# A change to a kernel

A Trainium2 kernel in raw Bass for eight cores. Each change is traced through the code before it is run; then its result is given, and at the end why.

## The inputs

From the reference program:

~~~python
D_MODEL = 1024
BATCH = 16
SEQ = 256
DEPTH = 1
DEC_BATCH = 8
DEC_SEQ = 1024
PAST_LEN = 512
GRID_W = 64
N_DIFF_HEADS = 6
DIFF_HEAD_DIM = 64
DIFF_V_DIM = 2 * DIFF_HEAD_DIM
N_FOURIER_HEADS = 4
FOURIER_HEAD_DIM = 64
D_FOURIER = N_FOURIER_HEADS * FOURIER_HEAD_DIM
D_ATTN = N_DIFF_HEADS * DIFF_V_DIM
D_MIX = D_FOURIER + D_ATTN
D_QK = N_DIFF_HEADS * 2 * DIFF_HEAD_DIM
D_IN = D_FOURIER + 2 * D_QK + D_ATTN
D_FF = 2816
CONV_W = 3
ROPE_THETA = 10000.0
EPS = 1e-6
Q_BLOCK = 128
def setup_inputs(seed: int = 0) -> dict:
    key = jax.random.key(seed)
    ks = jax.random.split(key, 26)
    f32 = jnp.float32
    def nrm(k, shape, s):
        return jax.random.normal(k, shape, f32) * s
    return {
        'x_prompt': nrm(ks[0], (BATCH, SEQ, D_MODEL), 1.0),
        'x_sample': nrm(ks[1], (DEC_BATCH, DEC_SEQ, D_MODEL), 1.0),
        'cache_k': nrm(ks[2], (DEC_BATCH, DEPTH, N_DIFF_HEADS, PAST_LEN, 2, DIFF_HEAD_DIM), 1.0),
        'cache_v': nrm(ks[3], (DEC_BATCH, DEPTH, N_DIFF_HEADS, PAST_LEN, DIFF_V_DIM), 1.0),
        'c': nrm(ks[4], (DEC_BATCH, D_MODEL), 1.0),
        'c_ctx': nrm(ks[5], (D_MODEL,), 1.0),
        'norm1_g': 1.0 + nrm(ks[6], (DEPTH, D_MODEL), 0.02),
        'norm2_g': 1.0 + nrm(ks[7], (DEPTH, D_MODEL), 0.02),
        'w_ada': nrm(ks[8], (DEPTH, D_MODEL, 6 * D_MODEL), 0.5 * D_MODEL ** -0.5),
        'b_ada': nrm(ks[9], (DEPTH, 6 * D_MODEL), 0.02),
        'w_in': nrm(ks[10], (DEPTH, D_MODEL, D_IN), D_MODEL ** -0.5),
        'q_norm_g': 1.0 + nrm(ks[11], (DEPTH, DIFF_HEAD_DIM), 0.02),
        'k_norm_g': 1.0 + nrm(ks[12], (DEPTH, DIFF_HEAD_DIM), 0.02),
        'lam_q1': nrm(ks[13], (DEPTH, DIFF_HEAD_DIM), 0.1),
        'lam_k1': nrm(ks[14], (DEPTH, DIFF_HEAD_DIM), 0.1),
        'lam_q2': nrm(ks[15], (DEPTH, DIFF_HEAD_DIM), 0.1),
        'lam_k2': nrm(ks[16], (DEPTH, DIFF_HEAD_DIM), 0.1),
        'subln_g': 1.0 + nrm(ks[17], (DEPTH, DIFF_V_DIM), 0.02),
        'w_out': nrm(ks[18], (DEPTH, D_MIX, D_MODEL), D_MIX ** -0.5),
        'w_gate': nrm(ks[19], (DEPTH, D_MODEL, D_FF), D_MODEL ** -0.5),
        'w_up': nrm(ks[20], (DEPTH, D_MODEL, D_FF), D_MODEL ** -0.5),
        'conv_w': nrm(ks[21], (DEPTH, CONV_W, D_FF), CONV_W ** -0.5),
        'conv_b': nrm(ks[22], (DEPTH, D_FF), 0.02),
        'w_down': nrm(ks[23], (DEPTH, D_FF, D_MODEL), D_FF ** -0.5),
    }
~~~

## The kernel

This version passes the check below. Parts that the changes do not touch are left out, as marked.

~~~python
import numpy as np
import ml_dtypes
import concourse.bass as bass
import concourse.mybir as mybir
from concourse.bass_utils import run_bass_kernel_spmd
from contextlib import ExitStack
F32 = mybir.dt.float32
BF16 = mybir.dt.bfloat16
AF = mybir.ActivationFunctionType
ALU = mybir.AluOpType
D = 1024
H = 6
DFF = 2816
NFC = DFF // 128
EPS = 1e-6
LAM_INIT = 0.8 - 0.6 * 1.0
NCORES = 8
NTOK = 1536
NV = 171
V_BADA, V_N1, V_N2, V_CS, V_CC, V_CW, V_CB, V_QG, V_KG, V_SG = 0, 48, 56, 64, 72, 80, 146, 168, 169, 170
def build_nc():
    nc = bass.Bass("TRN2", target_bir_lowering=False)
    def din(name, shape, dt=F32):
        return nc.dram_tensor(name, list(shape), dt, kind="ExternalInput").ap()
    def dout(name, shape, dt=F32):
        return nc.dram_tensor(name, list(shape), dt, kind="ExternalOutput").ap()
# ... lines 27 to 46 left out
    with es:
        def sb(name, shape, dt=F32):
            return es.enter_context(nc.sbuf_tensor(name, list(shape), dt))
        def sem(name):
            return es.enter_context(nc.semaphore(name))
        ps_all = es.enter_context(nc.psum_tensor("ps_all", [128, 4096], F32))
        def bank(i, n=512, off=0):
            return ps_all[:, i * 512 + off: i * 512 + off + n]
# ... lines 55 to 61 left out
        lam_t = sb("lam_t", [128, 8])
        epsc = sb("epsc", [128, 1])
        tmp16 = sb("tmp16", [128, 3, 16])
        dftc = sb("dftc", [128, 1026], BF16)[:]
# ... lines 66 to 69 left out
        ARENA_BYTES = R0 + 131456
        arena = sb("arena", [128, ARENA_BYTES // 4])
        def carve(off, shape, dt=F32):
            n = 1
            for s_ in shape[1:]:
                n *= s_
            if dt == F32:
                assert off + 4 * n <= ARENA_BYTES
                ap = arena[:, off // 4: off // 4 + n]
            else:
                assert off + 2 * n <= ARENA_BYTES
                ap = arena[:, off // 4: off // 4 + n // 2].bitcast(BF16)
            if len(shape) == 3:
                ap = ap.rearrange("p (a b) -> p a b", a=shape[1])
            elif len(shape) == 4:
                ap = ap.rearrange("p (a b c) -> p a b c", a=shape[1], b=shape[2])
            return ap
# ... lines 87 to 105 left out
        bS = carve(R0 + 110880, [128, 512])
        win_slots = [carve(o_, [128, 8, 512], BF16) for o_ in (R0 + 61728, R0 + 69920, R0 + 78112, 0, 8192)]
        sq_r = [carve(R0 + 86304 + i * 1024, [128, 512], BF16) for i in range(2)]
        qnb_r = [carve(R0 + 88352 + i * 1024, [128, 512], BF16) for i in range(2)]
        ln_r = [carve(R0 + 90400 + i * 2048, [128, 512]) for i in range(2)]
        qn_r = [carve(R0 + 94496 + i * 2048, [128, 512]) for i in range(2)]
        t1_r = [carve(R0 + 98592 + i * 2048, [128, 512]) for i in range(2)]
        t2_b = carve(R0 + 129408, [128, 512])
        ropeT = carve(R0 + 102688, [128, 2, 1024])
        cosT, sinT = ropeT[:, 0, :], ropeT[:, 1, :]
        vst_r = [carve(R0 + 113024 + i * 3072, [128, 768]) for i in range(2)]
        kst_r = [carve(R0 + 119168 + i * 2048, [128, 512]) for i in range(2)]
        kT_cache = carve(R0 + 123264, [128, 6, 512], BF16)
        V_cache = carve(R0 + 61728, [128, 4, 6, 130], BF16)
        NE = 8
        E_r = [carve(R0 + 67968 + i * 2048, [128, 2, 512], BF16) for i in range(NE)]
        oS = R0 + 67968 + NE * 2048
        OS = [carve(oS + i * 4128, [128, 8, 129]) for i in range(2)]
        wsq = [carve(oS + i * 4128, [128, 4, 128]) for i in range(2)]
        oS += 2 * 4128
        w_r = [carve(oS + i * 2048, [128, 4, 128]) for i in range(2)]
        oS += 2 * 2048
        on_r = [carve(oS + i * 1024, [128, 4, 128], BF16) for i in range(2)]
        oS += 2 * 1024
        rz = [carve(oS + i * 128, [128, 8]) for i in range(2)]
        rho = [carve(oS + i * 128 + 32, [128, 4]) for i in range(2)]
        rsq = [carve(oS + i * 128 + 48, [128, 4]) for i in range(2)]
        ssq = [carve(oS + i * 128 + 64, [128, 4]) for i in range(2)]
        vv = [carve(oS + i * 128 + 80, [128, 4]) for i in range(2)]
        rs = [carve(oS + i * 128 + 96, [128, 4]) for i in range(2)]
        tsc = [carve(oS + i * 128 + 112, [128, 4]) for i in range(2)]
        oS += 256
        xn2e = carve(oS, [128, 512])
        oS += 2048
        rstd2 = [carve(oS, [128, 512]), carve(R0 + 129408, [128, 512]), carve(R0 + 34080, [128, 512])]
        oS += 2048
        assert oS <= R0 + 104736
        wout = carve(R0 + 104736, [128, 8, D], BF16)
        wa1 = [carve(R0 + o_, [128, 8, 256], BF16) for o_ in (104736, 108832, 113024, 117120)]
        NX = 3
        wgx = [carve(R0 + 12480 + f * 4096, [128, 8, 128], BF16) for f in range(NX)]
        wux = [carve(R0 + 12480 + f * 4096 + 2048, [128, 8, 128], BF16) for f in range(NX)]
        sq2e = [carve(R0 + o_, [128, 512], BF16) for o_ in [24768 + k * 1024 for k in range(6)] + [121120, 122144]]
        sq2 = [carve(R0 + 31008 + i * 1024, [128, 512], BF16) for i in range(3)]
        xn2 = [carve(R0 + 36128 + i * 2048, [128, 512]) for i in range(3)]
        uT = carve(R0, [128, NFC, NTOK], BF16)
        NGU = 6
        t1x_r = [carve(R0 + 42272 + i * 2048, [128, 512]) for i in range(3)]
        t1f = [carve(R0 + 67584 + i * 6144, [128, NTOK]) for i in range(2)]
        wg_r = [carve(R0 + 79872 + i * 4096, [128, 8, 128], BF16) for i in range(NGU)]
        wu_r = [carve(R0 + 79872 + i * 4096 + 2048, [128, 8, 128], BF16) for i in range(NGU)]
        wd_off = [104448, 110080, 115712, 121344, 79872 + 4096, 79872 + 9728, 79872 + 15360, 104448]
        wd = [carve(R0 + o_, [128, NFC, 128], BF16) for o_ in wd_off]
        neglam = lam_t[:, 5:6]
        sgs = lam_t[:, 6:7]
        d_vec, d_cbf, d_lamb = [sem("d_" + n) for n in ("vec", "cbf", "lamb")]
        d_x = [[sem("d_x%d_%d" % (i, q)) for q in range(4)] for i in range(3)]
        d_wa0 = [sem("d_wa0_%d" % i) for i in range(8)]
        d_wa1 = [sem("d_wa1_%d" % i) for i in range(4)]
        d_win = [sem("d_win%d" % i) for i in range(5)]
        d_win0b, d_win1b = sem("d_win0b"), sem("d_win1b")
# ... lines 167 to 189 left out
        f_rz, f_rho, f_rsq, f_w, f_sq = sem("f_rz"), sem("f_rho"), sem("f_rsq"), sem("f_w"), sem("f_sq")
        f_ss, f_vv, f_ln, f_rs, f_t = sem("f_ss"), sem("f_vv"), sem("f_ln"), sem("f_rs"), sem("f_t")
        f_on, f_tr, f_ok = sem("f_on"), sem("f_tr"), sem("f_ok")
        op_mm, x1_ok, sq2_ok, ss2_mm = sem("op_mm"), sem("x1_ok"), sem("sq2_ok"), sem("ss2_mm")
# ... lines 194 to 203 left out
        NU = len(order)
        xf_no = [sum(1 for m, b in order[:u] if m < 2) for u in range(NU)]
        qk_no = [sum(1 for m, b in order[:u] if m >= 2) for u in range(NU)]
        rope_no = [sum(1 for m, b in order[:u] if m >= 2 and b < 2) for u in range(NU)]
        def unit(t):
            return order[t] + (t,) if 0 <= t < NU else (0, 0, -1)
        def is_qk(t):
            return 0 <= t < NU and order[t][0] >= 2
        def is_rope(t):
            return is_qk(t) and order[t][1] < 2
        def last_unit(g):
            return max(u for u in range(NU) if order[u][0] // 4 == g)
        def kst_unit(hh):
            return order.index((8 + hh, 2))
        pj_banks = (2, 4, 0, 1)
        first_unit = [min(u for u in range(NU) if order[u][1] == b) for b in n1_blocks]
        h_dve = [(0, 2, 3, 5, 6), (0, 2, 3, 5, 6), tuple(range(8))]
        h_act = [(1, 4, 7), (1, 4, 7), ()]
        def h_count(parts, i, k):
            return sum(len(p) for p in parts[:i]) + sum(1 for c_ in parts[i] if c_ <= k)
        def ss1_bank(i):
            return (0, 1, 6)[i]
        sq1_at = [(2, 0, 5), (2, 1, 6), (2, 2, 7), (2, 3, 7)]
        rstd1_at = {8: 2}
        xn1_at = {8: (2, 0, 1), 9: (2, 1, 2), 10: (2, 2, 3), 11: (2, 3, 4)}
        T_UH, T_U, T_POS, T_PR = 18, 19, (24, 26), 28
        T_V = (16, 17, 18, 23, 25, 27, 30, 32, 34, 36, 39, 42)
        T_END = NU + 2
        v_order = (8, 9, 0, 1, 10, 11) + tuple(range(2, 8))
        v_no = [v_order.index(i) for i in range(12)]
        f2 = [(fc, p_) for p_ in range(2) for fc in range(2)]
        groups = []
        for hh in range(H):
            groups.append(("p", hh, 1024))
            groups.append(("s", hh, 0))
        for hh in range(H):
            groups.append(("s", hh, 512))
        NG = len(groups)
        aun = []
        for gi, (kind, hh, q0) in enumerate(groups):
            nt = 12 if kind == "s" else 2
            for ti in range(nt):
                aun.append((gi, ti, ti == 0, ti == nt - 1))
        NA = len(aun)
        NP = NA // 2
        pairs = [(0, 1), (2, 3)]
        p_end = [max(u for u in range(NA) if aun[u][0] == g) // 2 + 1 for g in range(NG)]
        p_last = max(g for g in range(NG) if groups[g][0] == "p")
        q0_last = max(g for g in range(NG) if groups[g][2] == 0)
        handover = set(p + 1 for p in p_end)
        ln_at = [min(2 * p_end[g] + 8, NA - 1) for g in range(NG)]
        def slot(p):
            return (p, 0 if p in handover else 1)
        ada_at = [slot(p) for p in (5, 8, 9, 10, 14, 15, 16, 18, 21, 22, 23, 25, 28, 29, 30, 32)]
        tr_at = [slot(p_end[g] + 5) for g in range(q0_last)] + [(49, 0), (55, 0), (61, 0), (67, 0), (73, 0), (78, 1)]
        op_at = [[(p, 1 if p == first and first != 43 else slot(p)[1]) for p in (first, first + 1, first + 2)]
                 for first in (43, 46, 49, 52, 55, 58, 61, 64)]
        ss_at = [(69, 1), (70, 1), (71, 1)]
        b7_users = [u for t_, u in sorted(
            [(ada_at[n], ("ada", n)) for n in range(16)] + [(tr_at[g], ("tr", g)) for g in range(NG - 1)]
            + [(op_at[j][0], ("op", j)) for j in range(8)] + [(ss_at[0], ("ss", 0))])]
        b7_users.append(("tr", NG - 1))
        b7_before = {b7_users[i]: b7_users[i - 1] for i in range(1, len(b7_users))}
        def done(at):
            return at[0] + (0.9 if at[1] else 0.4)
        blocks = (2, 0, 1)
        u_p = max(u for u in range(NA) if groups[aun[u][0]][0] == "p")
        def combine_key(g):
            return p_end[g] + (1.57 if p_end[g] + 1 in p_end else 0.6)
        fin_order = sorted([(p_end[g] + 0.55, "ev", g) for g in range(NG)]
                           + [(combine_key(g), "w", g) for g in range(NG)]
                           + [(p_end[g] + 3.3, "ss", g) for g in range(NG - 1)]
                           + [(p_end[g] + 4.75, "on", g) for g in range(NG - 1)]
                           + [(done(tr_at[g]), "mix", g) for g in range(NG - 1)]
                           + [(done(ada_at[n]), "ada", n) for n in range(16)]
                           + [(done(ada_at[15]) + 0.05, "g2", 0)]
                           + [(done(op_at[j][2]), "x1", j) for j in range(8)]
                           + [(ss_at[2][0] + 1.7 + 0.8 * k, "h2", k) for k in range(8)])
        pool_order = sorted([(combine_key(g) + 0.9, "sq", g) for g in range(NG)]
                            + [(done(ada_at[n - 4]) + 0.02, "wa", n) for n in range(4, 16)]
                            + [(done(ada_at[15]) + 0.02, "wout", 0)]
                            + [(p_end[p_last] + 1 + f, "gux", f) for f in range(NX)])
        def k_tile(g, ti, p_):
            kind, hh, q0 = groups[g]
            if kind == "p":
                return kT_p[:, hh, 256 * p_ + ti * 128: 256 * p_ + (ti + 1) * 128]
            if ti >= 8:
                return kT_cache[:, hh, (ti - 8) * 128:(ti - 7) * 128]
            return kT_s[:, hh, ti * 128:(ti + 1) * 128]
        def q_cols(g, c0, n):
            kind, hh, q0 = groups[g]
            if kind == "p":
                return qT_p[:, hh, c0:c0 + n]
            return qT_s[:, hh, q0 + c0:q0 + c0 + n]
        def v_tile(g, ti, qb):
            kind, hh, q0 = groups[g]
            if kind == "p":
                return V_own[:, 8 + 2 * (qb // 2) + ti, hh, 0:129]
            if ti >= 8:
                return V_cache[:, ti - 8, hh, 0:129]
            return V_own[:, ti, hh, 0:129]
        def o_region(r):
            o0 = (4 + r // 3) * 512 + (r % 3) * 129
            return ps_all[:, o0:o0 + 129]
        def mixed(k, b):
            return (foT[:, k] if k < 2 else mixT[:, k])[:, b * 512:(b + 1) * 512]
        def ffn_bank(f, i):
            return (6 * f + i) % 8
        def tail_bank(i, m):
            return (0, 1, 2)[m % 3] if i == 1 else (4, 5, 6)[m % 3]
        def early_bank(f, i):
            return ((2, 5), (0, 3), (1, 4))[f][i]
        def done_g(f):
            return 3 * f - min(f, NX)
        def done_cv(f):
            return 4 * f - 2 * min(f, NX)
        def nblk(f):
            return 2 if f < NX else 3
        def wg(f):
            return wgx[f] if f < NX else wg_r[(f - NX) % NGU]
        def wu(f):
            return wux[f] if f < NX else wu_r[(f - NX) % NGU]
        def down_bank(j):
            return (6 * NFC + j) % 8
        def t1x(f):
            return t1x_r[f]
        def halves(ap, a, e):
            return ap.rearrange("p (s t) -> p s t", s=2)[:, :, a:e]
        def taps(ap, a, e):
            return ap[:, 1024:1536].rearrange("p (s t) -> p s t", s=2)[:, :, a:e]
        def pe_program(h):
            def ada_part(j, slots, landed, bk):
                for qq in range(4):
                    h.wait_ge(landed[qq], 16)
                    for c2 in range(2):
                        c = 2 * qq + c2
                        for k in range(8):
                            ins = h.matmul(bank(bk, 2, 2 * c), slots[qq][:, k, c2 * 128:(c2 + 1) * 128], sT[:, k, :], start=(k == 0), stop=(k == 7))
                    ins.then_inc(ada_mm, 1)
            def sumsq1(i, q):
                if i == 2:
                    h.wait_ge(ada_ev, 2)
                h.wait_ge(sq1_ok, 4 * i + q + 1)
                for k in (2 * q, 2 * q + 1):
                    ins = h.matmul(bank(ss1_bank(i)), ones_bf, sq1[:, k, :], start=(k == 0), stop=(k == 7))
                ins.then_inc(ss1_mm, 1)
# ... lines 350 to 356 left out
            def project(u):
                m, b = order[u]
                g, mc = m // 4, m % 4
                h.wait_ge(d_win[g], 16)
                if g == 0 and mc < 2:
                    h.wait_ge(d_win0b, 16)
                if g == 1 and mc >= 2:
                    h.wait_ge(d_win1b, 16)
                if u == 0:
                    h.wait_ge(ln1_ok, 2)
                if u >= 4 and order[u - 4][0] < 2:
                    h.wait_ge(xf_cp, xf_no[u - 4] + 1)
                if u >= 4 and order[u - 4][0] >= 2:
                    h.wait_ge(qn_ok, qk_no[u - 4] + 1)
                for k in range(8):
# ... lines 372 to 380 left out
            def mean_square(u):
                v = qk_no[u]
                h.wait_ge(sq_ok, v + 1)
                if v > 0:
                    h.wait_ge(ln_ok, v)
                h.matmul(bank(3), blk64, sq_r[v % 2], start=True, stop=True).then_inc(ms_mm, 1)
            def rotate(u):
                w = rope_no[u]
                h.wait_ge(cast_ok, w + 1)
                if w > 0:
                    h.wait_ge(t2_ok, w)
                h.matmul(bank(5), perm, qnb_r[w % 2], start=True, stop=True).then_inc(rot_mm, 1)
            def fourier_halves():
                h.wait_ge(d_dftc, 16)
                h.wait_ge(xf_cp, 6)
                h.wait_ge(xh_ok, 2)
                h.wait_ge(xr_ok, 1)
                h.wait_ge(v_eva, 2)
                for fc in range(2):
                    ins = h.matmul(ps_all[0:1, 6 * 512 + fc * 128:6 * 512 + fc * 128 + 128], xh[:, fc:fc + 1], dftc[:, 0:128], start=True, stop=True)
                ins.then_inc(uh_mm, 1)
            def fourier_channels(i):
# ... lines 403 to 405 left out
                if i == 1:
                    h.wait_ge(v_evd, 3)
                if i >= 2 and i % 2 == 0:
                    h.wait_ge(fu_eva, i // 2)
                if i >= 2 and i % 2 == 1:
                    h.wait_ge(fu_evd, i // 2)
                for fc in range(2):
# ... lines 413 to 433 left out
            def fourier_prompt(n):
# ... lines 435 to 444 left out
                for jl in range(2):
                    for cs in range(2):
                        ins = h.matmul(bank(6 + n % 2, 256), u_tok[:, 4 + 2 * p_ + jl, fc * 256 + cs * 128: fc * 256 + cs * 128 + 128],
                                       dftp[:, jl, cs * 256: cs * 256 + 256], start=(jl == 0 and cs == 0), stop=(jl == 1 and cs == 1))
                ins.then_inc(f2_mm, 1)
            def values(n):
# ... lines 451 to 474 left out
            for t in range(T_END):
                if t < NU:
                    project(t)
                if t >= NU and t in T_V:
                    values(T_V.index(t))
                for i, q, t_ in sq1_at:
# ... lines 481 to 493 left out
                if T_PR <= t < T_PR + 2:
                    fourier_prompt(2 * (t - T_PR))
                    fourier_prompt(2 * (t - T_PR) + 1)
                if t < NU and t in T_V:
                    values(T_V.index(t))
            def bank7_free(user):
                kind, n = b7_before.get(user, ("none", 0))
                if kind == "tr":
                    h.wait_ge(f_ok, n + 1)
                if kind == "ada":
                    h.wait_ge(ada_ev, 2 + n + 1)
                if kind == "op":
                    h.wait_ge(x1_ok, n + 1)
                if kind == "ss":
                    h.wait_ge(ln2_ok, n + 1)
            def ada_quarter(n):
                bank7_free(("ada", n))
                h.wait_ge(d_wa1[n % 4], 16 * (n // 4 + 1))
                for c2 in range(2):
                    for k in range(8):
                        ins = h.matmul(bank(7, 2, 2 * c2), wa1[n % 4][:, k, c2 * 128:(c2 + 1) * 128], sT[:, k, :], start=(k == 0), stop=(k == 7))
                ins.then_inc(ada_mm, 1)
            def out_proj(j, part):
                b, m = 2, j
                if part == 0:
                    bank7_free(("op", j))
                    h.wait_ge(f_ok, p_last + 1)
                    h.wait_ge(d_wout, 16)
                for k in ((0, 1, 2), (3, 4, 5), (6, 7))[part]:
                    ins = h.matmul(bank(7), wout[:, k, m * 128:(m + 1) * 128], mixed(k, b), start=(k == 0), stop=(k == 7))
                if part == 2:
                    ins.then_inc(op_mm, 1)
            def sumsq2_all(part):
                if part == 0:
                    bank7_free(("ss", 0))
                    h.wait_ge(sq2_ok, 8)
                for k in ((0, 1, 2), (3, 4, 5), (6, 7))[part]:
                    ins = h.matmul(bank(7), ones_bf, sq2e[k], start=(k == 0), stop=(k == 7))
                if part == 2:
                    ins.then_inc(ss2_mm, 1)
            def transposes(g):
                h.wait_ge(f_on, g + 1)
                bank7_free(("tr", g))
                for qb in range(4):
                    ins = h.matmul(bank(7, 128, qb * 128), on_r[g % 2][:, qb, :], ident, start=True, stop=True)
                ins.then_inc(f_tr, 1)
# ... lines 540 to 561 left out
            def weighted_values(u):
                g, ti, first, last = aun[u]
                E = E_r[u % NE]
# ... lines 565 to 574 left out
                for r in range(8):
# ... lines 576 to 578 left out
                    ins = h.matmul(o_region(r), E[:, r // 4, qb * 128:(qb + 1) * 128], v_tile(g, ti, qb),
                                   start=first and r % 3 == 0, stop=last, skip_group_check=True)
                    if last and r in (2, 5):
                        ins.then_inc(o_mm, 1)
                ins.then_inc(av_mm, 1)
            def early_gate(f):
                if f == 0:
                    h.wait_ge(h2_d, 8)
                h.wait_ge(d_gux[f], 32)
                for k in range(8):
                    ins = h.matmul(bank(early_bank(f, 0)), wgx[f][:, k, :], hT[:, k, 1024:1536], start=(k == 0), stop=(k == 7))
                ins.then_inc(gx_mm, 1)
            def early_up(f):
                if f == 0:
                    h.wait_ge(x1_ok, 24)
                for k in range(8):
                    ins = h.matmul(bank(early_bank(f, 1)), wux[f][:, k, :], hT[:, k, 1024:1536], start=(k == 0), stop=(k == 7))
                ins.then_inc(ux_mm, 1)
            def visitors(at):
                if at in tr_at:
                    transposes(tr_at.index(at))
                if at in ada_at:
                    ada_quarter(ada_at.index(at))
                for j in range(8):
                    if at in op_at[j]:
                        out_proj(j, op_at[j].index(at))
                if at in ss_at:
                    sumsq2_all(ss_at.index(at))
# ... lines 607 to 615 left out
            def sumsq2(i, m):
                h.wait_ge(sq2_ok, 8 * i + m + 1)
                h.matmul(bank((7, 3, 7)[i]), ones_bf, sq2[(8 * (i - 1) + m) % 3], start=(m == 0), stop=(m == 7)).then_inc(ss2_mm, 1)
            def out_proj_unit(i, m):
                b = blocks[i]
                if m >= 3:
                    h.wait_ge(x1_ok, 8 * i + m - 2)
                for k in range(8):
                    ins = h.matmul(bank(tail_bank(i, m)), wout[:, k, m * 128:(m + 1) * 128], mixed(k, b),
                                   start=(k == 0), stop=(k == 7))
                ins.then_inc(op_mm, 1)
                if m >= 2:
                    sumsq2(i, m - 2)
            h.wait_ge(f_ok, q0_last + 1)
            h.wait_ge(e_ok, NA)
            for m in range(8):
                out_proj_unit(1, m)
                if m == 5:
                    transposes(NG - 1)
            h.wait_ge(o_ev, 3 * NG)
            h.wait_ge(f_ok, NG)
            for m in range(8):
                out_proj_unit(2, m)
                if m < 2:
                    sumsq2(1, 6 + m)
            def gate_block(f, b):
                if f >= NX:
                    h.wait_ge(d_gu[(f - NX) % NGU], 32 * ((f - NX) // NGU + 1))
                if f == 1 and b == 0:
                    h.wait_ge(h2_d, 12)
                    h.wait_ge(h2_a, 4)
                if f == 1 and b == 1:
                    h.wait_ge(ln2_ok, 3)
                if f == 0:
                    h.wait_ge(cvx_ok, (4, 6)[b])
                if b == 2:
                    h.wait_ge(cv_ok, done_cv(f))
                elif f >= 2:
                    h.wait_ge(uT_ok, done_g(f - 2) + (b + 2 if f - 2 >= NX else 2))
                for k in range(8):
                    if f == 1 and b == 1:
                        if k % 2 == 0:
                            h.wait_ge(h2_d, 12 + k // 2 + 1)
# ... lines 659 to 662 left out
            def up_block(f, b):
                if f == 0:
                    h.wait_ge(uTx_ok, (2, 3)[b])
                if b < 2 and f >= 1:
                    h.wait_ge(cv_ok, done_cv(f))
                if b == 2:
                    h.wait_ge(uT_ok, done_g(f - 1) + 1)
                for k in range(8):
                    ins = h.matmul(bank(ffn_bank(f, 3 + b)), wu(f)[:, k, :], hT[:, k, b * 512:(b + 1) * 512], start=(k == 0), stop=(k == 7))
                ins.then_inc(u_mm, 1)
# ... lines 673 to 692 left out
            for j in range(24):
# ... lines 694 to 700 left out
                for f in range(NFC):
                    if j < 3 and f == NFC - 2:
                        h.wait_ge(uT_ok, done_g(NFC - 2) + b + 1)
                    if j < 3 and f == NFC - 1:
                        h.wait_ge(uT_ok, done_g(NFC - 1) + b + 1)
                    ins = h.matmul(bank(down_bank(j)), wd[d_][:, f, :], uT[:, f, b * 512:(b + 1) * 512], start=(f == 0), stop=(f == NFC - 1))
                ins.then_inc(dn_mm, 1)
        def act_program(h):
            cond = vec[:, V_CS:V_CS + 16]
            h.wait_ge(d_vec, 16)
            h.activation(out=tmp16[:, 0, :], in_=cond, func=AF.Exp, scale=-1.0).then_inc(s_cexp, 1)
            h.wait_ge(s_eps, 1)
            def square_x(i, q):
                b = n1_blocks[i]
                h.wait_ge(d_x[b][q], 16)
                if i > 0:
                    h.wait_ge(ss1_mm, 4 * (i - 1) + q + 1)
                h.activation(out=sq1[:, 2 * q:2 * q + 2, :], in_=x[b][:, 2 * q:2 * q + 2, :], func=AF.Square).then_inc(sq1_ok, 1)
            def rstd_of(i):
                h.wait_ge(ss1_mm, 4 * i + 4)
                h.activation(out=rstd1[i], in_=bank(ss1_bank(i)), func=AF.Ln, bias=epsc[:]).then_inc(ln1_ok, 1)
                h.wait_ge(ln1_ok, i + 1)
                h.activation(out=rstd1[i], in_=rstd1[i], func=AF.Exp, scale=-0.5).then_inc(rs1_ok, 1)
            def h_on_act(i, q0, q1):
                b = n1_blocks[i]
                cnd = 0 if b < 2 else 1
                if i == 0:
                    h.wait_ge(s_G, 1)
                    h.wait_ge(ada_ev, 2)
                for k in h_act[i]:
                    if q0 <= k // 2 < q1:
                        h.wait_ge(xn_ok, 4 * i + k // 2 + 1)
                        h.activation(out=hT[:, k, b * 512:(b + 1) * 512], in_=x[b][:, k, :], func=AF.Identity,
                                     scale=G1[:, k, cnd:cnd + 1], bias=mods[:, 0, k, cnd:cnd + 1]).then_inc(h_a, 1)
            for i in range(2):
                for q in range(4):
                    square_x(i, q)
                rstd_of(i)
            h.wait_ge(s_pre, 5)
            h.activation(out=lam_t[:, 2:4], in_=lam_t[:, 0:2], func=AF.Exp).then_inc(s_cexp, 1)
            h_on_act(0, 0, 4)
            h_on_act(1, 0, 4)
            def squared(u):
                m, b = order[u]
                h.wait_ge(pj_mm, u + 1)
                src_ = bank(pj_banks[u % 4])
                if m < 2 and b == 1:
                    h.wait_ge(xr_ok, 1)
                    h.activation(out=xh[:, m:m + 1], in_=bank(pj_banks[u % 4], 1), func=AF.Copy).then_inc(xh_ok, 1)
                    h.activation(out=xr[:, m, 511:0:-1], in_=bank(pj_banks[u % 4], 511, 1), func=AF.Copy).then_inc(xf_cp, 1)
                elif m < 2:
                    dst = xp[:, m, :] if b == 2 else xe[:, m, :]
                    h.activation(out=dst, in_=src_, func=AF.Copy).then_inc(xf_cp, 1)
# ... lines 754 to 758 left out
            def rstd_of_unit(u):
                v = qk_no[u]
                h.wait_ge(ms_mm, v + 1)
                if v >= 2:
                    h.wait_ge(qn_ok, v - 1)
                h.activation(out=ln_r[v % 2], in_=bank(3), func=AF.Ln, bias=epsc[:]).then_inc(ln_ok, 1)
                h.wait_ge(ln_ok, v + 1)
                h.activation(out=ln_r[v % 2], in_=ln_r[v % 2], func=AF.Exp, scale=-0.5).then_inc(rs_ok, 1)
            def values(n):
                i = v_order[n]
                h.wait_ge(v_mm, n + 1)
                if i < 8:
                    h.activation(out=V_own[:, i, 0:2, 0:128], in_=bank(6, 256).rearrange("p (h d) -> p h d", d=128), func=AF.Copy).then_inc(v_eva, 1)
                else:
                    if i >= 10:
                        h.wait_ge(v_cast, i - 9)
                        h.wait_ge(d_nv[i % 2], 16)
                    h.activation(out=vst_r[i % 2][:, 0:256], in_=bank(6, 256), func=AF.Copy).then_inc(v_eva, 1)
# ... lines 777 to 781 left out
                for i, q, t_ in sq1_at:
                    if t == t_:
                        square_x(i, q)
                if t in rstd1_at:
                    rstd_of(rstd1_at[t])
                if t == T_UH:
                    h.wait_ge(uh_mm, 1)
                    h.activation(out=uh, in_=ps_all[0:1, 6 * 512:6 * 512 + 256], func=AF.Copy).then_inc(uh_ok, 1)
                if T_U <= t < T_U + 4:
                    h.wait_ge(fu_mm, 2 * (t - T_U) + 1)
                    h.activation(out=u_tok[:, 2 * (t - T_U), :], in_=bank(6), func=AF.Copy).then_inc(fu_eva, 1)
                if t in T_POS:
                    fc = T_POS.index(t)
                    h.wait_ge(fs_mm, fc + 1)
                    if fc == 1:
                        h.wait_ge(fs_ok, 3)
                    h.activation(out=bS, in_=bank(7), func=AF.Copy).then_inc(fs_b, 1)
                    h.activation(out=foT[:, fc, 512:513], in_=bank(7, 1), func=AF.Copy).then_inc(fs_t, 1)
                if T_PR <= t < T_PR + 2:
                    n = 2 * (t - T_PR) + 1
                    fc, p_ = f2[n]
                    h.wait_ge(f2_mm, n + 1)
                    h.activation(out=foT[:, fc, 1024 + 256 * p_:1280 + 256 * p_], in_=bank(7, 256), func=AF.Copy).then_inc(f2_eva, 1)
                if t in T_V:
                    values(T_V.index(t))
            def rstd_of_block(i):
                h.wait_ge(ss2_mm, (1, 9, 17)[i])
                h.activation(out=rstd2[i], in_=bank((7, 3, 7)[i]), func=AF.Ln, bias=epsc[:]).then_inc(ln2_ok, 1)
                h.wait_ge(ln2_ok, i + 1)
                h.activation(out=rstd2[i], in_=rstd2[i], func=AF.Exp, scale=-0.5).then_inc(rs2_ok, 1)
            def rstd_of_group(g):
                h.wait_ge(f_vv, g + 1)
                h.activation(out=rs[g % 2], in_=vv[g % 2], func=AF.Ln, scale=1.0 / 128, bias=epsc[:]).then_inc(f_ln, 1)
                h.wait_ge(f_ln, g + 1)
                h.activation(out=rs[g % 2], in_=rs[g % 2], func=AF.Exp, scale=-0.5).then_inc(f_rs, 1)
            def early_linear(f):
                h.wait_ge(gx_mm, f + 1)
                h.activation(out=t1x(f), in_=bank(early_bank(f, 0)), func=AF.Identity,
                             scale=vec[:, V_CW + 22 + f:V_CW + 22 + f + 1], bias=vec[:, V_CB + f:V_CB + f + 1]).then_inc(t1x_a, 1)
            def early_silu(f):
                h.wait_ge(cvx_ok, 2 * f + 2)
                h.activation(out=t1x(f), in_=t1x(f), func=AF.Silu).then_inc(six_ok, 1)
            def square_x1(i, m):
                h.wait_ge(x1_ok, 8 * i + m + 1)
                if i == 0:
                    h.wait_ge(av_mm, u_p + 1)
                    dst = sq2e[m]
                else:
                    n = 8 * (i - 1) + m
                    if n >= 3:
                        h.wait_ge(ss2_mm, 1 + n - 2)
                    dst = sq2[n % 3]
                h.activation(out=dst, in_=x[blocks[i]][:, m, :], func=AF.Square).then_inc(sq2_ok, 1)
            for t in range(NA):
                E = E_r[t % NE]
                pr = pairs[t % 2]
                h.wait_ge(qk_mm, t + 1)
                if t >= NE:
                    h.wait_ge(av_mm, t - NE + 1)
                h.activation(out=E.rearrange("p c n -> p (c n)"), in_=ps_all[:, pr[0] * 512: pr[0] * 512 + 1024],
                             func=AF.Exp, scale=0.125).then_inc(e_ok, 1)
                for g in range(NG - 1):
                    if ln_at[g] == t:
                        rstd_of_group(g)
                for j in range(8):
                    if t == 2 * op_at[j][2][0] + 4:
                        square_x1(0, j)
                if t == 2 * ss_at[2][0] + 2:
                    rstd_of_block(0)
            def h2_odd(i, k):
                b = blocks[i]
                h.wait_ge(xn2_ok, 8 * i + k + 1)
                h.activation(out=hT[:, k, b * 512:(b + 1) * 512], in_=xn2[1 + (k // 2) % 2], func=AF.Identity,
                             scale=G2[:, k, 0:1], bias=mods[:, 3, k, 0:1]).then_inc(h2_a, 1)
            for m in range(8):
                square_x1(1, m)
                if m == 2:
                    rstd_of_group(NG - 1)
            rstd_of_block(1)
            for m in range(8):
                square_x1(2, m)
                if m % 2 == 1:
                    h2_odd(1, m)
            early_linear(0)
            rstd_of_block(2)
            for k in range(1, 8, 2):
                h2_odd(2, k)
                if k in (3, 7):
                    early_linear(1 + k // 7)
            for f in range(NX):
                early_silu(f)
            for f in range(NFC):
                w1 = vec[:, V_CW + 22 + f:V_CW + 22 + f + 1]
# ... lines 875 to 878 left out
                if f >= 2:
                    h.wait_ge(uT_ok, done_g(f - 1))
                h.activation(out=t1[:, 0:1024], in_=ps_all[:, g0 * 512:g0 * 512 + 1024], func=AF.Identity, scale=w1, bias=cb).then_inc(t1_a, 1)
                if f == NX:
                    h.wait_ge(uTx_ok, NX)
                if f >= NX:
                    h.wait_ge(g_mm, done_g(f) + 3)
                    h.activation(out=t1[:, 1024:1536], in_=bank(ffn_bank(f, 2)), func=AF.Identity, scale=w1, bias=cb).then_inc(t1_a, 1)
                h.wait_ge(cv_ok, done_cv(f + 1))
                cols = 1536 if f >= NX else 1024
                h.activation(out=t1[:, 0:cols], in_=t1[:, 0:cols], func=AF.Silu).then_inc(si_ok, 1)
        def dve_program(h):
            cond = vec[:, V_CS:V_CS + 16]
            h.memset(epsc[:], EPS).then_inc(s_eps, 1)
            h.wait_ge(s_cexp, 1)
            h.tensor_scalar(out=tmp16[:, 1, :], in0=tmp16[:, 0, :], scalar1=1.0, scalar2=None, op0=ALU.add).then_inc(s_pre, 1)
# ... lines 895 to 910 left out
            def ada_mods(g, j):
                h.wait_ge(ada_mm, 4 * g + 4)
                h.tensor_tensor(out=mods[:, j, :, :], in0=bank(6 + g, 16).rearrange("p (c t) -> p c t", t=2),
                                in1=vec[:, V_BADA + j * 8:V_BADA + j * 8 + 8].unsqueeze(2).to_broadcast([128, 8, 2]), op=ALU.add).then_inc(ada_ev, 1)
            def scale_of(Gm, j, vcol, evicted):
                h.wait_ge(ada_ev, evicted)
                h.scalar_tensor_tensor(out=Gm[:], in0=mods[:, j, :, :], scalar=1.0, in1=vec[:, vcol:vcol + 8].unsqueeze(2).to_broadcast([128, 8, 2]),
                                       op0=ALU.add, op1=ALU.mult).then_inc(s_G, 1)
            def norm1(i, q0, q1):
                b = n1_blocks[i]
                if q0 == 0:
                    h.wait_ge(rs1_ok, i + 1)
                for q in range(q0, q1):
                    xq = x[b][:, 2 * q:2 * q + 2, :]
                    h.tensor_tensor(out=xq, in0=xq, in1=rstd1[i].unsqueeze(1).to_broadcast([128, 2, 512]), op=ALU.mult).then_inc(xn_ok, 1)
                    if i == 2:
                        h_on_dve(i, q)
            def h_on_dve(i, q):
                b = n1_blocks[i]
                cnd = 0 if b < 2 else 1
                for k in h_dve[i]:
                    if k // 2 == q:
                        h.wait_ge(xn_ok, 4 * i + q + 1)
                        h.tensor_scalar(out=hT[:, k, b * 512:(b + 1) * 512], in0=x[b][:, k, :], scalar1=G1[:, k, cnd:cnd + 1],
                                        scalar2=mods[:, 0, k, cnd:cnd + 1], op0=ALU.mult, op1=ALU.add).then_inc(h_d, 1)
# ... lines 936 to 948 left out
            def normalised(u):
# ... lines 950 to 953 left out
                h.wait_ge(rs_ok, v + 1)
                if b == 2 and m < 8:
                    dst = qT_p[:, m - 2, :]
                elif b == 2:
                    dst = kst_r[m % 2]
                    if m >= 10:
# ... lines 960 to 980 left out
            def values(n):
                i = v_order[n]
                h.wait_ge(v_mm, n + 1)
                if i < 8:
                    h.tensor_copy(out=V_own[:, i, 2:6, 0:128], in_=bank(7).rearrange("p (h d) -> p h d", d=128)).then_inc(v_evd, 1)
                else:
                    if i >= 10:
                        h.wait_ge(v_cast, i - 9)
                        h.wait_ge(d_nv[i % 2], 16)
                    h.tensor_copy(out=vst_r[i % 2][:, 256:768], in_=bank(7)).then_inc(v_evd, 1)
# ... lines 991 to 1016 left out
            def evict(g):
                s_ = g % 2
                u_last = max(u for u in range(NA) if aun[u][0] == g)
                o = OS[s_]
                of = o.rearrange("p r d -> p (r d)")
# ... lines 1022 to 1029 left out
            def combine(g):
                s_ = g % 2
                o = OS[s_]
                h.wait_ge(f_rz, g + 1)
                h.scalar_tensor_tensor(out=rho[s_].unsqueeze(2), in0=o[:, 0:4, 128:129], scalar=neglam, in1=rz[s_][:, 4:8].unsqueeze(2),
                                       op0=ALU.mult, op1=ALU.mult).then_inc(f_rho, 1)
                h.tensor_tensor(out=rsq[s_], in0=rz[s_][:, 0:4], in1=rz[s_][:, 0:4], op=ALU.mult).then_inc(f_rsq, 1)
                h.wait_ge(f_rho, g + 1)
                for qb in range(4):
                    h.scalar_tensor_tensor(out=w_r[s_][:, qb, :], in0=o[:, 4 + qb, 0:128], scalar=rho[s_][:, qb:qb + 1], in1=o[:, qb, 0:128],
                                           op0=ALU.mult, op1=ALU.add).then_inc(f_w, 1)
            def sum_of_squares(g):
                s_ = g % 2
                h.wait_ge(f_sq, g + 1)
                h.tensor_reduce(out=ssq[s_], in_=wsq[s_], axis=mybir.AxisListType.X, op=ALU.add).then_inc(f_ss, 1)
                h.wait_ge(f_ss, g + 1)
                h.wait_ge(f_rsq, g + 1)
                h.tensor_tensor(out=vv[s_], in0=ssq[s_], in1=rsq[s_], op=ALU.mult).then_inc(f_vv, 1)
            def scaled(g):
                s_ = g % 2
                h.wait_ge(f_rs, g + 1)
                h.tensor_tensor(out=tsc[s_], in0=rs[s_], in1=rz[s_][:, 0:4], op=ALU.mult).then_inc(f_t, 1)
                h.wait_ge(f_t, g + 1)
                h.tensor_tensor(out=on_r[s_], in0=w_r[s_], in1=tsc[s_].unsqueeze(2).to_broadcast([128, 4, 128]), op=ALU.mult).then_inc(f_on, 1)
            def to_mix(g):
                kind, hh, q0 = groups[g]
                h.wait_ge(f_tr, g + 1)
                h.tensor_scalar(out=mixT[:, 2 + hh, q0:q0 + 512], in0=bank(7), scalar1=sgs, scalar2=None, op0=ALU.mult).then_inc(f_ok, 1)
            def ada_quarter_mods(n):
                j, c0 = 2 + n // 4, 2 * (n % 4)
                h.wait_ge(ada_mm, 8 + n + 1)
                h.tensor_tensor(out=mods[:, j, c0:c0 + 2, :], in0=bank(7, 4).rearrange("p (c t) -> p c t", t=2),
                                in1=vec[:, V_BADA + j * 8 + c0:V_BADA + j * 8 + c0 + 2].unsqueeze(2).to_broadcast([128, 2, 2]), op=ALU.add).then_inc(ada_ev, 1)
            def residual(j, src_):
                b, m = blocks[j // 8], j % 8
                cnd = 0 if b < 2 else 1
                h.wait_ge(op_mm, j + 1)
                if j == 0:
                    h.wait_ge(s_G, 2)
                if m == 0:
                    h.wait_ge(d_xr[b], 16)
                h.scalar_tensor_tensor(out=x[b][:, m, :], in0=src_, scalar=mods[:, 2, m, cnd:cnd + 1], in1=x[b][:, m, :],
                                       op0=ALU.mult, op1=ALU.add).then_inc(x1_ok, 1)
# ... lines 1073 to 1089 left out
            def early_conv(f):
                gp = bank(early_bank(f, 0))
                w0 = vec[:, V_CW + f:V_CW + f + 1]
                w2 = vec[:, V_CW + 44 + f:V_CW + 44 + f + 1]
                h.wait_ge(t1x_a, f + 1)
                h.scalar_tensor_tensor(out=halves(t1x(f), 1, 256), in0=halves(gp, 0, 255), scalar=w0, in1=halves(t1x(f), 1, 256), op0=ALU.mult, op1=ALU.add).then_inc(cvx_ok, 1)
                h.wait_ge(cvx_ok, 2 * f + 1)
                h.scalar_tensor_tensor(out=halves(t1x(f), 0, 255), in0=halves(gp, 1, 256), scalar=w2, in1=halves(t1x(f), 0, 255), op0=ALU.mult, op1=ALU.add).then_inc(cvx_ok, 1)
            def early_product(f):
                h.wait_ge(six_ok, f + 1)
                h.wait_ge(ux_mm, f + 1)
                h.tensor_tensor(out=uT[:, f, 1024:1536], in0=t1x(f), in1=bank(early_bank(f, 1)), op=ALU.mult).then_inc(uTx_ok, 1)
# ... lines 1102 to 1137 left out
            for f in range(NFC):
# ... lines 1139 to 1143 left out
                gp = bank(ffn_bank(f, 2)).rearrange("p (s t) -> p s t", s=2)
                h.wait_ge(t1_a, 2 * f + 2 - min(f + 1, NX))
                h.scalar_tensor_tensor(out=t1[:, 1:1024], in0=gs[:, 0:1023], scalar=w0, in1=t1[:, 1:1024], op0=ALU.mult, op1=ALU.add).then_inc(cv_ok, 1)
                if f >= NX:
# ... lines 1148 to 1163 left out
        def pool_program(h):
            def load_win(g):
                h.dma_start(out=win_slots[g], in_=w_in[g]).then_inc(d_win[g], 16)
# ... lines 1167 to 1184 left out
            def reload_x(b):
                h.dma_start(out=x[b], in_=xT[:, b, :, :]).then_inc(d_xr[b], 16)
# ... lines 1187 to 1201 left out
            def cast_values(n):
                i = v_order[n]
                h.wait_ge(v_evd, n + 1)
                h.wait_ge(v_eva, n + 1)
                h.tensor_copy(out=V_own[:, i, :, 0:128], in_=vst_r[i % 2].rearrange("p (h d) -> p h d", d=128)).then_inc(v_cast, 1)
# ... lines 1207 to 1223 left out
            def load_wa1(n):
                if n >= 4:
                    h.wait_ge(ada_mm, 8 + n - 3)
                h.dma_start(out=wa1[n % 4], in_=w_ada[8 + n]).then_inc(d_wa1[n % 4], 16)
# ... lines 1228 to 1254 left out
            def load_gu(f):
                s_ = (f - NX) % NGU
                if f >= NX + NGU:
                    h.wait_ge(u_mm, done_g(f - NGU) + 3)
                h.dma_start(out=wg_r[s_], in_=w_gate[f]).then_inc(d_gu[s_], 16)
                h.dma_start(out=wu_r[s_], in_=w_up[f]).then_inc(d_gu[s_], 16)
            h.wait_ge(f_ok, NG)
            h.wait_ge(h2_d, 8)
            for f in range(NX, NX + NGU):
# ... lines 1264 to 1287 left out
            def store_keys(hh):
                h.wait_ge(qn_ok, qk_no[kst_unit(hh)] + 1)
                h.dma_start(out=nkT[:, hh, :], in_=kst_r[hh % 2]).then_inc(d_nk[hh % 2], 16)
            def store_values(ti):
                pi, tt = ti // 2, ti % 2
                h.wait_ge(v_eva, v_no[8 + ti] + 1)
                h.wait_ge(v_evd, v_no[8 + ti] + 1)
                h.dma_start(out=nv[pi, :, tt * 128:(tt + 1) * 128, :].rearrange("h s d -> s h d"),
                            in_=vst_r[ti % 2].rearrange("p (h d) -> p h d", d=128)).then_inc(d_nv[ti % 2], 16)
# ... lines 1297 to 1319 left out
def _consts():
# ... lines 1321 to 1347 left out
    C = np.zeros((128, 128)); Sn = np.zeros((128, 128))
# ... lines 1349 to 1352 left out
    rows = np.concatenate([np.tile(alt, (128, 1)), alt[:128, None], np.zeros((128, 1))], 1)
# ... lines 1354 to 1358 left out
    def posdft(n):
        tt = np.arange(n)
        aa = 2 * np.pi * ((np.outer(tt, tt)) % n) / n
        sc = 1.0 / np.sqrt(n * 64.0)
        m = np.concatenate([np.cos(aa) * sc, -np.sin(aa) * sc], 1)
        return m.reshape(n // 128, 128, 2 * n).transpose(1, 0, 2).astype(bf)
    return dict(c_bf=cbf, c_rope=rope, c_dftc=dftc, c_dfts=dfts, c_dftp=posdft(256))
_CACHE = {}
def _in_maps(inp):
# ... lines 1368 to 1370 left out
    def chunks(w, cols):
        w = np.asarray(w, np.float32)
        return np.ascontiguousarray(w.reshape(w.shape[0] // 128, 128, w.shape[1] // cols, cols).transpose(2, 1, 0, 3))
# ... lines 1374 to 1380 left out
    def col(v, n):
        return np.asarray(v, np.float32).reshape(n, 128).T
    maps = []
    for i in range(NCORES):
# ... lines 1385 to 1392 left out
        vt[:, V_QG] = np.tile(np.asarray(inp["q_norm_g"][0], np.float32), 2)
        vt[:, V_KG] = np.tile(np.asarray(inp["k_norm_g"][0], np.float32), 2)
# ... lines 1395 to 1417 left out
~~~

## The check

Each version is built for the chip and then run in the instruction-level simulator with its race detector on. The run must end, and the outputs must be finite and agree with the reference within bounds. A version can fail by a data race, a semaphore race, a deadlock, NaN or inf, wrong values, a read of memory that it has not written, or a refusal by the build. The simulator fills memory that was never written with NaN and refuses most reads of bytes that still belong to an earlier tile.

## Change 1, to the kernel above

~~~diff
--- before.py
+++ after.py
@@ -133,6 +133,8 @@
         ssq = [carve(oS + i * 128 + 64, [128, 4]) for i in range(2)]
         vv = [carve(oS + i * 128 + 80, [128, 4]) for i in range(2)]
         rs = [carve(oS + i * 128 + 96, [128, 4]) for i in range(2)]
+        vv2 = carve(oS, [128, 2, 32])[:, :, 20:24]
+        rs2 = carve(oS, [128, 2, 32])[:, :, 24:28]
         tsc = [carve(oS + i * 128 + 112, [128, 4]) for i in range(2)]
         oS += 256
         xn2e = carve(oS, [128, 512])
@@ -251,12 +253,13 @@
         p_last = max(g for g in range(NG) if groups[g][0] == "p")
         q0_last = max(g for g in range(NG) if groups[g][2] == 0)
         handover = set(p + 1 for p in p_end)
-        ln_at = [min(2 * p_end[g] + 8, NA - 1) for g in range(NG)]
+        with_next = [g % 2 == 1 and g < p_last for g in range(NG)]
+        ln_at = [-1 if with_next[g] else min(2 * p_end[g] + 8, NA - 1) for g in range(NG)]
         def slot(p):
             return (p, 0 if p in handover else 1)
-        ada_at = [slot(p) for p in (5, 8, 9, 10, 14, 15, 16, 18, 21, 22, 23, 25, 28, 29, 30, 32)]
-        tr_at = [slot(p_end[g] + 5) for g in range(q0_last)] + [(49, 0), (55, 0), (61, 0), (67, 0), (73, 0), (78, 1)]
-        op_at = [[(p, 1 if p == first and first != 43 else slot(p)[1]) for p in (first, first + 1, first + 2)]
+        ada_at = [slot(p) for p in (5, 8, 9, 10, 15, 16, 17, 18, 22, 23, 24, 25, 29, 30, 31, 32)]
+        tr_at = [slot(p_end[g + g % 2] + 5) for g in range(q0_last)] + [(49, 0), (55, 0), (61, 0), (67, 0), (73, 0), (78, 1)]
+        op_at = [[(p, 1 if p == first else slot(p)[1]) for p in (first, first + 1, first + 2)]
                  for first in (43, 46, 49, 52, 55, 58, 61, 64)]
         ss_at = [(69, 1), (70, 1), (71, 1)]
         b7_users = [u for t_, u in sorted(
@@ -273,7 +276,7 @@
         fin_order = sorted([(p_end[g] + 0.55, "ev", g) for g in range(NG)]
                            + [(combine_key(g), "w", g) for g in range(NG)]
                            + [(p_end[g] + 3.3, "ss", g) for g in range(NG - 1)]
-                           + [(p_end[g] + 4.75, "on", g) for g in range(NG - 1)]
+                           + [(p_end[g + with_next[g]] + 4.75, "on", g) for g in range(NG - 1)]
                            + [(done(tr_at[g]), "mix", g) for g in range(NG - 1)]
                            + [(done(ada_at[n]), "ada", n) for n in range(16)]
                            + [(done(ada_at[15]) + 0.05, "g2", 0)]
@@ -809,6 +812,11 @@
                 h.activation(out=rstd2[i], in_=bank((7, 3, 7)[i]), func=AF.Ln, bias=epsc[:]).then_inc(ln2_ok, 1)
                 h.wait_ge(ln2_ok, i + 1)
                 h.activation(out=rstd2[i], in_=rstd2[i], func=AF.Exp, scale=-0.5).then_inc(rs2_ok, 1)
+            def rstd_of_two_groups(g):
+                h.wait_ge(f_vv, g + 1)
+                h.activation(out=rs2, in_=vv2, func=AF.Ln, scale=1.0 / 128, bias=epsc[:]).then_inc(f_ln, 2)
+                h.wait_ge(f_ln, g + 1)
+                h.activation(out=rs2, in_=rs2, func=AF.Exp, scale=-0.5).then_inc(f_rs, 2)
             def rstd_of_group(g):
                 h.wait_ge(f_vv, g + 1)
                 h.activation(out=rs[g % 2], in_=vv[g % 2], func=AF.Ln, scale=1.0 / 128, bias=epsc[:]).then_inc(f_ln, 1)
@@ -841,7 +849,9 @@
                 h.activation(out=E.rearrange("p c n -> p (c n)"), in_=ps_all[:, pr[0] * 512: pr[0] * 512 + 1024],
                              func=AF.Exp, scale=0.125).then_inc(e_ok, 1)
                 for g in range(NG - 1):
-                    if ln_at[g] == t:
+                    if ln_at[g] == t and g > 0 and with_next[g - 1]:
+                        rstd_of_two_groups(g)
+                    elif ln_at[g] == t:
                         rstd_of_group(g)
                 for j in range(8):
                     if t == 2 * op_at[j][2][0] + 4:
~~~

### Trace

1. The diff, in order.
 - Names: `vv2`, `rs2` are new views of the arena at `oS`, `[128, 2, 32]` sliced to columns 20:24 and 24:28.
 - Schedule: `with_next`, and `ln_at` = -1 for groups flagged by it.
 - `ada_at` moves some pair numbers (14→15, 15→16, 16→17, and likewise in later rows). `tr_at` becomes `slot(p_end[g + g % 2] + 5)`. The first part of `op_at` at 43 moves to sub-slot 1.
 - `fin_order`: the "on" key uses `p_end[g + with_next[g]]`.
 - ACT: `rstd_of_two_groups` is new, with increments of 2 on `f_ln` and `f_rs`.
 - ACT loop: dispatch between the two rstd functions.

2. The numbers. The groups are p, s alternating for hh 0..5 (g = 0..11), then six s groups (12..17), so NG = 18. A p group has 2 units and an s group 12, so NA = 84 + 72 = 156 and NP = 78. `p_end` = 1, 7, 8, 14, 15, 21, 22, 28, 29, 35, 36, 42, 48, 54, 60, 66, 72, 78. `p_last` = 10, `q0_last` = 11. `handover` = {2, 8, 9, 15, 16, 22, 23, 29, 30, 36, 37, 43, 49, ...}. `with_next` is true for g = 1, 3, 5, 7, 9.

3. Do the views alias the right words? `vv[i]` starts at `oS + i*128 + 80`, which is float 32i + 20; `rs[i]` is at float 32i + 24. `vv2[:, i]` and `rs2[:, i]` are the same four floats, and the lines stand before `oS += 256`. The bytes are written under the name `vv[s_]` by `sum_of_squares`. The operands are fp32 SBUF on ACT, stepping along the partition, which is legal. The views are exact.

4. Do the rstd counts balance? `ln_at`: g=0 at t=10; g=1 at -1 (never); g=2 at 24; g=4 at 38; g=10 at 80; g=11 at 92. At t=24, g=2 and `with_next[1]` is true, so `rstd_of_two_groups(2)` runs: `h.wait_ge(f_vv, g + 1)` is 3, so groups 0, 1, 2 are reduced. `f_ln` goes 1 → 3 and `h.wait_ge(f_ln, g + 1)` is 3. `f_rs` goes 1 → 3, which meets `scaled(1)` (2) and `scaled(2)` (3). At g=10 the value goes 9 → 11; g=11 then uses the single form with 12. The counts agree. An increment of 2 on a compute instruction is the one unusual point: the Trainium skill's overview says compute semaphores increment by 1. Nothing printed shows the builder refusing a 2.

5. Is anything overwritten between? For the pair (1, 2), `ss` 1 is at 10.3, `ss` 2 at 11.3, `on` 1 at 8 + 4.75 = 12.75, and `on` 2 at 12.75. `ev` 3 is at 14.55 and `w` 3 at 15.57, so `rz[1]` and `w_r[1]` still hold group 1 when `scaled(1)` reads them. `vv[1]` is rewritten by `ss` 3 at 17.3, after DVE has waited on `f_rs` in `scaled(1)`, which follows the ACT read. `rs[0]` is rewritten only after `f_vv` reaches 3, which DVE issues after `h.wait_ge(f_t, 1)` of `scaled(0)`. These hold.

6. The transposes. The first `tr_at` entries by hand:
 - g=0: `p_end[0] + 5` = 6, `(6, 1)`.
 - g=1: `p_end[2] + 5` = 13, `(13, 1)`.
 - g=2: `p_end[2] + 5` = 13, `(13, 1)`.
 - g=3 and g=4: `p_end[4] + 5` = 20, `(20, 1)` both.
 - g=9 and g=10: 41, `(41, 1)` both.
 Before the change the entries were 6, 12, 13, 19, 20, ..., all different. Question: does the PE issue both groups that share one slot?

7. The dispatch, unchanged by the diff, is `if at in tr_at: transposes(tr_at.index(at))`. A list's `index` returns the first match, so at `(13, 1)` it yields 1, and `transposes(1)` is issued. `transposes(2)` is never reached from here. The body of `transposes(g)` handles one group only: it waits `f_on` for g + 1, does four matmuls from `on_r[g % 2]`, and ends with `ins.then_inc(f_tr, 1)`. The other printed call is `transposes(NG - 1)` in the tail. Lines 607 to 615, after `visitors`, are left out; the diff does not touch them, and with distinct slots `visitors` already issued each of these groups once.

8. The semaphore values that follow. `f_tr` is 1 after group 0 and 2 after group 1. On DVE, `fin_order` holds "mix" 1 and "mix" 2 with key `done((13, 1))` = 13.9. `to_mix(1)` waits `f_tr` ≥ 2, passes, and raises `f_ok` to 2. `to_mix(2)` has `h.wait_ge(f_tr, g + 1)`, that is 3. The only remaining sources are later transposes.

9. Can the PE go on far enough to give the third increment? The next user of bank 7 is `ada_at[4]` = `slot(15)` = `(15, 0)`. `b7_users` sorts ("tr", 1), ("tr", 2), ("ada", 4), so `b7_before[("ada", 4)]` = ("tr", 2). `bank7_free` then waits `f_ok` ≥ 3. `f_ok` is 2, and its third increment is behind `to_mix(2)`. PE waits for DVE and DVE waits for PE. Even without this wait, `transposes(3)` at `(20, 1)` waits `f_on` ≥ 4, and "on" 3 has key 15 + 4.75 = 19.75, behind the blocked "mix" 2 in the DVE stream. Both routes are closed.

10. Does the run reach that point, or does something earlier stop it? `transposes(1)` needs `f_on` ≥ 2 from `scaled(1)` at 12.75, which needs ACT at t=24, whose printed waits are on scores of unit 24 and on `av_mm` 17, both earlier work. The `ada` users at 5, 8, 9, 10 keep their old slots. `sorted` breaks the ties by the tuples, so the duplicates raise no error in Python.

11. The remaining hunk briefly. `op_at[0]` starting at `(43, 1)` stays after tr 9/10 at 41 and keeps three distinct slots. It lies past the stall.

12. Weighing. The rstd merge and its views are sound. The increment of 2 is a small risk of a refusal. The duplicate slots drop the transposes of groups 2, 4, 6, 8 and 10, and the first omission leaves PE at `f_ok` ≥ 3 and DVE at `f_tr` ≥ 3 on every schedule. The expected outcome is a deadlock around pair 15.

Verdict before the run: it deadlocks (chance of passing: 3 in 100).

### Result

The version deadlocked.

~~~text
DeadlockException: Deadlock detected!
simulate(): machine quiescent with 5 timeline(s) still parked — deadlock:
  Core 0: PE waits for DVE, DVE waits for PE.
  Core 0: PE is stuck at I-2068 (EventSemaphore, just before kernel.py:517): f_ok (Sem228) is 2 and must be >= 3. DVE I-7703 (TensorScalarPtr, kernel.py:1067) would add 1, but comes 1 instruction after I-7702, where DVE is stuck; 15 more instructions would add to it.
  Core 0: DVE is stuck at I-7702 (EventSemaphore, just before kernel.py:1067): f_tr (Sem227) is 2 and must be >= 3. PE I-2289 (Matmult, kernel.py:541) would add 1, but comes 221 instructions after I-2068, where PE is stuck; 10 more instructions would add to it.
  Core 0: ACT is stuck at I-6546 (EventSemaphore, just before kernel.py:849): qk_mm (Sem210) is 32 and must be >= 33. PE I-2109 (Matmult, kernel.py:563) would add 1, but comes 41 instructions after I-2068, where PE is stuck; 123 more instructions would add to it.
  Core 0: SP is stuck at I-81 (EventSemaphore, just before kernel.py:1318): y_ok (Sem251) is 0 and must be >= 1. DVE I-8603 (TensorScalarPtr, kernel.py:1172) would add 1, but comes 901 instructions after I-7702, where DVE is stuck; 23 more instructions would add to it.
  Core 0: PL is stuck at I-343 (EventSemaphore, just before kernel.py:1237): ada_mm (Sem169) is 12 and must be >= 13. PE I-2085 (Matmult, kernel.py:517) would add 1, but comes 17 instructions after I-2068, where PE is stuck; 11 more instructions would add to it.
~~~

## Trying a fix

Steps 7 to 9 found this fault. PE's wait for `f_ok` at 3, with 2 held, guards bank 7 for `ada_quarter(4)`. DVE's wait for `f_tr` at 3, also with 2 held, is `to_mix(2)`; `transposes(2)` was never issued at `(13, 1)`.

~~~diff
--- before.py
+++ after.py
@@ -599,6 +599,7 @@
                 ins.then_inc(ux_mm, 1)
             def visitors(at):
-                if at in tr_at:
-                    transposes(tr_at.index(at))
+                for g in range(NG - 1):
+                    if tr_at[g] == at:
+                        transposes(g)
                 if at in ada_at:
                     ada_quarter(ada_at.index(at))
~~~

The loop issues both groups of a shared slot in order, so `f_tr` reaches 3 before `ada_quarter(4)`. `transposes(2)` waits for `f_ok` at 2, which `to_mix(1)` gives after both "on" steps, so bank 7 is not overwritten early and no cycle forms. The pairs (3, 4) to (9, 10) repeat this pattern. The remaining risk is a fault past pair 15, in the moved slots or in a left-out line, that the stall hid. Chance of passing: 90 in 100.

The patched version passed the check.

The run confirms the cure in the simulator; the patched version was not run on a chip. The merged rstd steps and shared slots stay. In each shared slot PE now waits for DVE's eviction of the first group before it starts the second, since both use bank 7. The forecast's order of the "on" and "mix" steps guesses at the left-out DVE loop over `fin_order`. The printed `ada_at`, `op_at` and `ss_at` hold no duplicates, so their `index` calls need no mending.

## Why change 1 failed

The rule comes from the code: a schedule list read through `index` gives one call per slot, because `index` returns only the first match, so two groups that share a slot lose one transpose. Before the change the distinct slots (6, 12, 13, 19, 20, ...) protected the dispatch.

A chip would hang too: the Trainium skill's page on hangs names unsatisfiable semaphore waits as a cause.

The trace in hindsight. Steps 6 and 7 decided it, and steps 8 and 9 drew the stall from them; these four hold. Step 10's list of ACT's printed waits at t=24 is incomplete: `rstd_of_two_groups(2)` also waits for `f_vv` 3, which `ss` 2 at 11.3 gives. The `f_tr` of 2 in the message shows that `transposes(1)` ran, and so that this wait was met.

Five steps leaned on left-out lines. Step 5 on `rz[1]` needs the hidden part of `evict`. Step 7 needs the hidden PE lines after `visitors`. Steps 5, 8, 9 and 10 assume that DVE follows `fin_order`, whose loop is not printed. The message settles steps 7 to 10 for this stall.

The doubt in step 4, `then_inc` of 2 on ACT, is settled for the check only: the patched version keeps it and passes. The run of the patched version showed no second fault behind the deadlock.

To carry over. When a change moves entries of a schedule list that is looked up by `list.index`, compute every entry and check that no two are equal, or make the dispatch issue every match as the patch does, then count the increments issued against the waits that remain.
